# A change to a kernel

A Trainium2 kernel in Tile. Each change is traced through the code before it is run; then its result is given, and at the end why.

## The inputs

From the reference program:

~~~python
D_MODEL = 1024
BATCH = 1
SEQ = 1024
DEPTH = 1
DEC_BATCH = 8
DEC_SEQ = 1
PAST_LEN = 8192
PAGE_SIZE = 128
GLA_HEADS = 4
GLA_DK = D_MODEL // 2 // GLA_HEADS
GLA_DV = D_MODEL // GLA_HEADS
GLA_KEY_WIDTH = GLA_HEADS * GLA_DK
GLA_VAL_WIDTH = GLA_HEADS * GLA_DV
GATE_RANK = 16
GATE_TAU = 16.0
CHUNK = 64
POOL_WINDOWS = (2, 4, 8, 16)
POOL_GROUPS = 4
POOL_WIDTH = D_MODEL
POOL_GROUP_DIM = POOL_WIDTH // POOL_GROUPS
POOL_HIST = max(POOL_WINDOWS) - 1
N_MEM = 256
XA_HEADS = 4
XA_HEAD_DIM = D_MODEL // XA_HEADS
XA_WIDTH = XA_HEADS * XA_HEAD_DIM
N_BRANCH = 3
BRANCH_WIDTH = D_MODEL
EPS = 1e-6
SPLITS = (GLA_KEY_WIDTH, GLA_KEY_WIDTH, GLA_VAL_WIDTH, GLA_VAL_WIDTH, GATE_RANK,
          POOL_WIDTH, POOL_WIDTH, XA_WIDTH, XA_WIDTH, N_BRANCH * D_MODEL)
N_IN = sum(SPLITS)
kernel_name = 'gla_pool_xattn_hybrid_step'
_drawn_inputs = setup_inputs
def setup_inputs(seed: int = 0) -> dict:
    key = jax.random.key(seed)
    ks = jax.random.split(key, 24)
    f32 = jnp.float32
    nrm = lambda kk, shape, scale: jax.random.normal(kk, shape, f32) * scale
    return {
        'x_prompt': nrm(ks[0], (BATCH, SEQ, D_MODEL), 1.0),
        'x_sample': nrm(ks[1], (DEC_BATCH, DEC_SEQ, D_MODEL), 1.0),
        'mem_prompt': nrm(ks[2], (BATCH, N_MEM, D_MODEL), 1.0),
        'cache_mem_k': nrm(ks[3], (DEPTH, DEC_BATCH, N_MEM, XA_HEADS, XA_HEAD_DIM), 1.0),
        'cache_mem_v': nrm(ks[4], (DEPTH, DEC_BATCH, N_MEM, XA_HEADS, XA_HEAD_DIM), 1.0),
        'state_gla': nrm(ks[5], (DEPTH, DEC_BATCH, GLA_HEADS, GLA_DK, GLA_DV), 1.0),
        'state_pool': nrm(ks[6], (DEPTH, DEC_BATCH, POOL_HIST, POOL_WIDTH), 1.0),
        'w_in': nrm(ks[7], (DEPTH, D_MODEL, N_IN), D_MODEL ** -0.5),
        'w_a2': nrm(ks[8], (DEPTH, GATE_RANK, GLA_KEY_WIDTH), GATE_RANK ** -0.5),
        'b_a': nrm(ks[9], (DEPTH, GLA_KEY_WIDTH), 0.1),
        'gla_gain': 1.0 + nrm(ks[10], (DEPTH, GLA_VAL_WIDTH), 0.1),
        'pool_w': nrm(ks[11], (DEPTH, POOL_GROUPS, POOL_GROUP_DIM, POOL_GROUP_DIM), POOL_GROUP_DIM ** -0.5),
        'pool_scale': 1.0 + nrm(ks[12], (DEPTH, POOL_WIDTH), 0.1),
        'w_mk': nrm(ks[13], (DEPTH, D_MODEL, XA_WIDTH), D_MODEL ** -0.5),
        'w_mv': nrm(ks[14], (DEPTH, D_MODEL, XA_WIDTH), D_MODEL ** -0.5),
        'w_branch': nrm(ks[15], (DEPTH, N_BRANCH, BRANCH_WIDTH, D_MODEL), BRANCH_WIDTH ** -0.5),
        'w_out': nrm(ks[16], (DEPTH, D_MODEL, D_MODEL), D_MODEL ** -0.5),
        'norm_gain': 1.0 + nrm(ks[17], (DEPTH, D_MODEL), 0.1),
        'final_gain': 1.0 + nrm(ks[18], (D_MODEL,), 0.1),
    }
def setup_inputs(seed=0):
    import zlib
    import numpy as np
    out = dict(_drawn_inputs(seed))
    spreads = {}
    factors = {}
    for name, (base, spread) in spreads.items():
        noise = np.random.default_rng([zlib.crc32(name.encode()), seed]).standard_normal(out[name].shape)
        drawn = base * np.exp(spread * noise) if base else spread * noise
        out[name] = __import__('jax').numpy.asarray(drawn.astype(out[name].dtype))
    for name, factor in factors.items():
        out[name] = (out[name] * factor).astype(out[name].dtype)
    return out
~~~

## The kernel

This version passes the check below. Parts that the changes do not touch are left out, as marked.

~~~python
import math
from contextlib import ExitStack
import concourse.bass as bass
import concourse.tile as tile
from concourse import mybir
from concourse.masks import make_identity
from concourse._compat import with_exitstack
F32 = mybir.dt.float32
F32R = mybir.dt.float32r
I32 = mybir.dt.int32
U8 = mybir.dt.uint8
BF16 = mybir.dt.bfloat16
# ... lines 13 to 15 left out
P = 128
D = 1024
T = 1024
NS = 8
TT = T + NS
NK = D // P
NH = 4
DK = 128
DV = 256
NM = 256
EPS = 1e-6
TAU = 16.0
CH = ((0, 384), (384, 384), (768, 264))
HT = TT // 2
QT = HT // 2
CT = 256
GATE = 16
NE = 30
NR = 15
WORK_A, WORK_B = 497.6, 108.0
WINDOWS = (2, 4, 8, 16)
HIST = 15
# ... lines 38 to 44 stand in the diff
                 x_p, x_s, mem, ck, cv, st_gla, st_pool, w_in, w_a2, b_a, gla_gain,
                 pool_w, pool_scale, w_mk, w_mv, w_branch, w_out, norm_gain, final_gain,
                 y_p, y_s, o_mk, o_mv, o_gla_p, o_pool_p, o_gla_s, o_pool_s):
    nc = tc.nc
    x_p, x_s, mem = x_p[0], x_s[:, 0, :], mem[0]
    ck, cv, st_gla, st_pool = ck[0], cv[0], st_gla[0], st_pool[0]
    w_in, w_a2, b_a, gla_gain = w_in[0], w_a2[0], b_a[0], gla_gain[0]
    pool_w, pool_scale, w_mk, w_mv = pool_w[0], pool_scale[0], w_mk[0], w_mv[0]
    w_branch, w_out, norm_gain = w_branch[0], w_out[0], norm_gain[0]
    y_p, y_s = y_p[0], y_s[:, 0, :]
    o_mk, o_mv = (o[0, 0].rearrange("m h d -> m (h d)") for o in (o_mk, o_mv))
    o_gla_p, o_pool_p, o_gla_s, o_pool_s = o_gla_p[0, 0], o_pool_p[0, 0], o_gla_s[0], o_pool_s[0]
    nosync = mybir.DependencyInfo(mybir.DependencyClass.NoSync, mybir.DependencyReason.DATA)
    table = {"load": None, "others": [], "exps": [], "new": []}
    def exp_ln_table():
        load = nc.scalar.add_instruction(mybir.InstLoadActFuncSet(
            act_func_set_id=EXP_LN_SET, name=nc.get_next_instruction_name(), engine=nc.scalar.engine,
            ins=[], outs=[]))
        for i in table["others"]:
            tc.add_manual_dep(load.ins, i.ins.name, nosync, reason="table set")
        table["load"], table["others"] = load, []
    def act(out, x, func, **kw):
        i = nc.scalar.activation(out, x, func, **kw)
        if func in (AF.Sigmoid, AF.Silu):
            table["others"].append(i)
            for e in table["exps"]:
                tc.add_manual_dep(i.ins, e.ins.name, nosync, reason="table set")
        else:
            tc.add_manual_dep(i.ins, table["load"].ins.name, nosync, reason="table set")
            table["new"].append(i)
        return i
# ... lines 76 to 78 left out
    cp = ctx.enter_context(tc.tile_pool(name="cp", bufs=1))
    dr = ctx.enter_context(tc.tile_pool(name="dr", bufs=1, space=bass.MemoryType.DRAM))
    ep = ctx.enter_context(tc.tile_pool(name="ep", bufs=NE))
    wk = ctx.enter_context(tc.tile_pool(name="wk", bufs=1))
    ps = ctx.enter_context(tc.tile_pool(name="ps", bufs=1, space=bass.MemoryType.PSUM))
    ctx.enter_context(tc.manual_schedule(engines={nc.tensor.engine, nc.sync.engine}))
    def PX():
        return ps.tile([P, 512], F32, tag="px", name="px", bufs=6)
    def PZ():
        return ps.tile([P, 512], F32, tag="pz", name="pz", bufs=2)
    def shaped(t, shape):
# ... lines 90 to 93 left out
        elif len(shape) == 3:
            t = t.rearrange("p (a b c) -> p a b c", a=shape[0], b=shape[1])
        return t
    def E(shape, dt=F32, name="e"):
        return shaped(ep.tile([P, EW], dt, tag="e", name=name), shape)
    def R(shape, dt=F32, name="r"):
        return shaped(wk.tile([P, HT], dt, tag="ring", name=name, bufs=NR), shape)
    def V(shape, dt=F32, name="v"):
        return shaped(wk.tile([P, HT], dt, tag="own", name=name, bufs=4), shape)
    def WS(shape, name="ws"):
        return shaped(wk.tile([P, 512], F32, tag="ws", name=name, bufs=2), shape)
    def RAW(name):
        return wk.tile([P, 4, CT], F32, tag="raw", name=name, bufs=3)
    def W2(name, dt=F32R):
        return wk.tile([P, 4, P], dt, tag="w2", name=name, bufs=8)
    def Q(name):
        return wk.tile([P, QT], F32, tag="q", name=name, bufs=5)
    def tiny(w, name="t", bufs=7):
        return wk.tile([P, 16], F32, tag="t", name=name, bufs=bufs)[:, :w]
    ident = cp.tile([P, P], F32, name="ident")
    make_identity(nc, ident)
    smask = cp.tile([P, CT], U8, name="smask")
# ... lines 116 to 122 left out
    rows = R([P], name="rows")
    nc.vector.memset(rows, 0.0)
    def vectors():
        t = PX()
        nc.tensor.transpose(t[:, :32], rows[:32], ident[:32, :32])
        with tc.issue_after(last["r"].ins):
            nc.vector.tensor_copy(vec, t[:, :32])
    ngain, ggain, pscale, bav = vec[:, 0:8], vec[:, 8:16], vec[:, 16:24], vec[:, 24:28]
# ... lines 131 to 135 left out
    for g, w in enumerate(WINDOWS):
# ... lines 137 to 140 left out
    for g, w in enumerate(WINDOWS):
# ... lines 142 to 149 left out
    nc.vector.tensor_reduce(gm[:, 0:2], ident.rearrange("p (j e r) -> p e j r", j=4, e=2), axis=AX.XY, op=ALU.add)
    nc.vector.tensor_tensor(gm[:, 2:3], gm[:, 0:1], gm[:, 1:2], op=ALU.subtract)
    second_copy, copy_sign = gm[:, 1:2], gm[:, 2:3]
    ssq = cp.tile([P, 16], F32, name="ssq")
    nc.vector.memset(ssq, 1.0)
    smp = cp.tile([P, 32 * NS], F32, name="smp")
    brs = [cp.tile([P, NK, NS], F32, name=f"brs{n}") if n != 1 else smp[:, :NK * NS].rearrange("p (k b) -> p k b", k=NK)
           for n in range(3)]
    als = cp.tile([P, NS], F32, name="als")
    als_parts = cp.tile([P, NS], F32R, name="alsp")
    S_XQ, S_Q, S_K, S_V, S_U = 0, 8, 12, 16, 24
    def smp_of(j, n=1):
        return smp[:, NS * j:NS * (j + n)].rearrange("p (a b) -> p a b", a=n)
    def scratch(n, name, shape):
        return [dr.tile(list(shape), F32, name=f"{name}{i}") for i in range(n)]
# ... lines 165 to 171 stand in the diff
    w2_scr = scratch(NH, "w2s", (P, 2, P))
    q_scr, k_scr = (scratch(2, s, PAIR) for s in ("qsc", "ksc"))
    vt_scr = scratch(NH, "vtsc", (T, DV))
    u_scr, xq_raw = (scratch(4, s, PAIR) for s in ("usc", "xqsc"))
    mix_scr = [None if n == 0 else scratch(4, f"mixsc{n}_", (P, 2, T)) for n in range(3)]
    on_scr = scratch(NH, "onsc", (DV // 32, 32, 2, 4, 2, 64))
    m_scr = [scratch(4, f"msc{n}_", PAIR) for n in range(3)]
    br_scr = [scratch(4, f"brsc{n}_", PAIR) for n in range(3)]
    last = {}
    def split(dst_hi, dst_lo, src, scale=None):
        if scale is None:
            last["hi"] = nc.scalar.activation(dst_hi, src, AF.Copy)
            last["lo"] = nc.vector.tensor_tensor(dst_lo, src, dst_hi.bitcast(F32), op=ALU.subtract)
        else:
            nc.scalar.activation(dst_hi, src, AF.Copy, scale=scale)
            nc.vector.scalar_tensor_tensor(dst_lo, src, scale, dst_hi.bitcast(F32), op0=ALU.mult, op1=ALU.subtract)
    def split_r(src, shape, name, scale=None):
        hi, lo = R(shape, F32R, name + "h"), R(shape, F32R, name + "l")
        split(hi, lo, src, scale)
        return hi, lo
    def split_in(x, shape, name, scale=None):
        hi, lo = R(shape, F32R, name + "h"), x.bitcast(F32R)
        split(hi, lo, x, scale)
        return hi, lo
    def mm3(out, lh, ll, rh, rl, start, stop, more=False):
        nc.tensor.matmul(out, lhsT=lh, rhs=rh, start=start, stop=False, skip_group_check=more)
        nc.tensor.matmul(out, lhsT=lh, rhs=rl, start=False, stop=False, skip_group_check=more)
        nc.tensor.matmul(out, lhsT=ll, rhs=rh, start=False, stop=stop, skip_group_check=more)
    def rstd_of(ssq, inv_n, parts=P, more=None):
# ... lines 201 to 204 left out
        if more is None:
            nc.vector.tensor_scalar(v, ssq, inv_n, EPS, op0=ALU.mult, op1=ALU.add)
            act(r, v, AF.Ln)
        else:
            act(r, ssq, AF.Ln, scale=inv_n, bias=more)
            nc.vector.scalar_tensor_tensor(v, ssq, inv_n, more, op0=ALU.mult, op1=ALU.add)
        nc.vector.tensor_scalar(hv, v, -0.5, None, op0=ALU.mult)
        last["rr"] = act(r, r, AF.Exp, scale=-0.5)
        if n == 1:
            nc.vector.scalar_tensor_tensor(q, r, hv, r, op0=ALU.mult, op1=ALU.mult)
        else:
            nc.vector.tensor_tensor(q, r, r, op=ALU.mult)
            nc.vector.tensor_tensor(q, q, hv, op=ALU.mult)
        last["r"] = nc.vector.scalar_tensor_tensor(r, q, 1.5, r, op0=ALU.add, op1=ALU.mult)
        return r
    xs_t = E([D], name="xs")[:NS]
    x_t, memx = [], []
    def load_x(tb):
        x_t.append(E([D], name=f"x{tb}"))
        nc.sync.dma_start(out=x_t[tb], in_=x_p[tb * P:(tb + 1) * P, :])
    wa = R([NK, 32], name="wa")
# ... lines 226 to 228 left out
    ORDER = (2, 1, 0)
    class Pair:
        def __init__(self, src, dst, s0=None, gated=None, turned=False, branch=None):
            self.src, self.dst, self.s0, self.gated, self.raw = src, dst, s0, gated, [None, None]
            self.turned, self.branch = turned, branch
        def load(self, i, queue=nc.sync):
            raw = RAW("raw")
            queue.dma_start(out=raw, in_=self.src.rearrange("(k p) n -> p k n", p=P)[:, 4 * i:4 * i + 4])
            self.raw[i] = raw
        def operands(self):
            lo, hi = self.raw
            a11, a12, a21, a22 = lo[:, :, :P], hi[:, :, :P], lo[:, :, P:], hi[:, :, P:]
            def of(x, y, op, s=None):
                s = wk.tile([P, 4, P], F32, tag="ws", name="ws", bufs=2) if s is None else s
                nc.vector.tensor_tensor(s, x, y, op=op)
                return s
            def parts(src, name):
                h, l = W2(name + "h"), W2(name + "l")
                split(h, l, src)
                return h, l
            yield parts(a11, "a11")
            yield parts(a12, "a12")
            s1 = of(a21, a22, ALU.add)
            s2 = of(s1, a11, ALU.subtract)
            yield parts(s2, "s2")
            yield parts(s1, "s1")
            yield parts(of(a11, a21, ALU.subtract), "s3")
            yield parts(of(a12, s2, ALU.subtract, s2), "s4")
            yield parts(a22, "a22")
    def cols_of(off):
        return w_in[:, off:off + 2 * P]
    pairs = []
    for off, dst, s0, n in ((O_XQ, xq_raw, S_XQ, 4), (O_Q, q_scr, S_Q, 2), (O_K, k_scr, S_K, 2),
                            (O_V, vt_scr, S_V, 4), (O_U, u_scr, S_U, 4)):
        pairs += [Pair(cols_of(off + 2 * P * j), dst[j], s0=s0 + 2 * j, turned=off == O_V)
              for j in range(n)]
    for n in ORDER:
        pairs += [Pair(cols_of(O_M + n * D + 2 * P * j), m_scr[n][j]) for j in range(4)]
    for n, off in ((2, O_XG), (0, O_G), (1, O_PG)):
# ... lines 268 to 274 stand in the diff
    for i in range(NPAIR):
        seq += [(i, j) for j in range(1, 5)]
        if i + 1 < NPAIR:
            seq.append((i + 1, 0))
        seq += [(i, 5), (i, 6)]
    RIGHT = ("11", "21", "t2", "t1", "t3", "22", "t4")
    AHEAD = 3
    FIRST_ON_ACT = 4
    left, prep = {}, {"n": 0}
    def prepare(n):
        while prep["n"] < min(n + 1, len(seq)):
            i, j = seq[prep["n"]]
            p = pairs[i]
# ... lines 288 to 290 left out
            if (i, j) == (0, 1):
                pairs[1].load(0)
            if i + 1 < NPAIR and j in (1, 4) and i + 1 >= FIRST_ON_ACT:
                with tc.issue_after(last["hi"].ins):
                    pairs[i + 1].load(j // 4, nc.scalar)
            elif j == 4 and i + 1 < NPAIR:
                pairs[i + 1].load(1)
            elif j == 6 and i + 2 < FIRST_ON_ACT:
                pairs[i + 2].load(0)
            prep["n"] += 1
    memT, memT_done = [], []
    def mem_transposed():
        for k2 in range(NK // 2):
# ... lines 304 to 308 left out
            memT.append(R([2, NM], name="memT"))
            nc.vector.tensor_copy(memT[k2].rearrange("p j m -> p (j m)"), t)
    def mem_weights(n):
        h, o = divmod(n, 2)
        if n == 0:
            raw = [RAW("wm") for _ in range(2)]
            for i in range(2):
                nc.sync.dma_start(out=raw[i], in_=w_mk[i * 512:(i + 1) * 512, :DV].rearrange("(k p) n -> p k n", p=P))
            return [raw[i // 2][:, 2 * (i % 2):2 * (i % 2) + 2] for i in range(4)]
        raw = [R([2, DV], name="wm") for _ in range(4)]
        for i in range(4):
            nc.sync.dma_start(out=raw[i], in_=(w_mk, w_mv)[o][i * 256:(i + 1) * 256, h * DV:(h + 1) * DV]
                              .rearrange("(k p) n -> p k n", p=P))
        return raw
    def W2S(dt):
        return wk.tile([P, 2, P], dt, tag="w2s", name="w2s", bufs=1)
    gate = {}
    def gate_loads():
        for i in range(2):
            gate["w", i] = wk.tile([P, CT], F32, tag="st", name="w2r", bufs=2).rearrange("p (h n) -> p h n", h=2)
            for j in range(8):
                nc.gpsimd.dma_start(out=gate["w", i][16 * j:16 * j + GATE],
                                    in_=w_a2[:, i * CT:(i + 1) * CT].rearrange("r (h n) -> r h n", h=2))
    def gate_weights():
        for i in range(2):
            w = gate["w", i]
            hi = wk.tile([P, CT], F32R, tag="alc", name="w2h", bufs=2).rearrange("p (h n) -> p h n", h=2)
            split(hi, w.bitcast(F32R), w)
            for j, x in enumerate((hi.bitcast(F32), w)):
                for h in range(2):
                    nc.gpsimd.dma_start(out=w2_scr[2 * i + h][:, j], in_=x[:, h])
    def gate_inputs_load(i):
        for c in range(2):
            gate["al", i, c] = wk.tile([P, CT], F32, tag="st", name="alr", bufs=2)
            nc.sync.dma_start(out=gate["al", i, c], in_=al_scr[i][:, c * CT:(c + 1) * CT])
    def stacked(hi, x):
        nc.scalar.activation(hi, x, AF.Copy, scale=copy_sign)
        nc.gpsimd.tensor_scalar(x, x, second_copy, None, op0=ALU.mult)
        nc.gpsimd.tensor_tensor(hi, hi.bitcast(F32), x, op=ALU.add)
    def gate_inputs(i):
        if i == 0:
            stacked(als_parts, als)
        for c in range(2):
            hi = wk.tile([P, CT], F32R, tag="alc", name="alh", bufs=2)
            stacked(hi, gate["al", i, c])
            nc.gpsimd.dma_start(out=alp_scr[i][:, c * CT:(c + 1) * CT], in_=hi.bitcast(F32))
# ... lines 355 to 370 left out
    def mem_units():
# ... lines 372 to 375 left out
        for n in range(NH):
            h, o = divmod(n, 2)
            raw = loads.pop(0)
# ... lines 379 to 411 left out
        for n, (o, k) in enumerate(steps):
            gate_step(n)
            if k == 0:
                ts = [PZ() for _ in range(2)]
# ... lines 416 to 455 left out
    def quarter_transposed(g, h, on_act):
        for k2 in range(NK // 2):
# ... lines 458 to 465 left out
            c0 = (g % 2) * 256
            dst = h[k2][:, :, c0:c0 + 256]
            if k2 in on_act:
                for j in range(2):
                    with tc.issue_after(last["rr"].ins):
                        nc.scalar.activation(dst[:, j], t[:, j * 256:(j + 1) * 256], AF.Copy,
                                             scale=ngain[:, 2 * k2 + j:2 * k2 + j + 1])
# ... lines 473 to 495 left out
        hi, lo = (E([2, HT], F32R, name=f"o{name}{k}{j}") for j in range(2))
# ... lines 497 to 505 left out
    def operand_split(v, name):
        for x in turn.pop(("x", name)):
            wide = not isinstance(x, list)
            hi = E([2, HT], F32R, name=f"v{name}h")
            lo = x.bitcast(F32R) if wide else E([2, HT], F32R, name=f"v{name}l")
            with tc.issue_after(last["hi"].ins), tc.issue_after(last["lo"].ins):
                for y, h, l in [(x, hi, lo)] if wide else [(x[q], hi[:, q], lo[:, q]) for q in range(2)]:
                    split(h, l, y)
            ops.setdefault((v, name), []).append((hi, lo))
    def difference(x, y, out, name):
        with tc.issue_after(last["lo"].ins):
# ... lines 517 to 519 left out
    def turnover(i, j):
        for at, n in TURNS.items():
            v, step = 1 + list(TURNS).index(at), (i - at, j)
            if step == (-2, 3):
                block_loaded(n, "12", R)
                block_loaded(n, "11", R)
            elif step == (-1, 0):
                block_loaded(n, "22", R)
            elif step == (-2, 6):
                block_loaded(n, "21", V)
            elif step == (-1, 1):
                difference(turn["12"], turn["11"], turn["11"], "t1")
            elif step == (-1, 2):
                difference(turn["22"], turn["12"], turn["12"], "t3")
            elif step == (-1, 3):
                difference(turn["22"], turn["11"], turn["22"], "t2")
            elif step == (-1, 4):
                difference(turn["21"], turn["22"], turn["21"], "t4")
            elif step == (-1, 5):
                operand_loaded(n, "11")
            elif step == (0, 1):
                operand_split(v, "11")
            elif step == (0, 2):
                operand_loaded(n, "21")
            elif step == (0, 3):
                operand_split(v, "t2")
            elif step == (0, 4):
                operand_split(v, "21")
            elif step == (1, 0):
                operand_split(v, "t1")
            elif step == (0, 5):
                operand_split(v, "t3")
            elif step == (0, 6):
                operand_loaded(n, "22")
            elif step == (1, 1):
                operand_split(v, "22")
            elif step == (1, 2):
                operand_split(v, "t4")
    def version(i):
        return pairs[i].branch[0] + 1 if pairs[i].branch else 0
    def product(acc, n, start):
        i, j = seq[n]
        lh, ll = left[i, j]
        for c in range(2):
            for k in range(4):
                hi, lo = ops[version(i), RIGHT[j]][k // 2]
                rh, rl = (x[:, k % 2, c * QT:(c + 1) * QT] for x in (hi, lo))
                mm3(acc[c][:, :QT], lh[:, k, :], ll[:, k, :], rh, rl, start and k == 0, k == 3, not start)
            yield c
    def run_product(n):
        i, j = seq[n]
        p = pairs[i]
        def saved(acc, c, name):
            r = Q(name)
            nc.scalar.activation(r, acc[c][:, :QT], AF.Copy)
            return r
        def piece(t, h, c):
            return t[:, h, c * QT:(c + 1) * QT]
        def diagonal(x, e):
            if e == 0:
                return x[:, 0:16].rearrange("p (a b) -> p a b", b=4)[:, 0:4:3]
            return x[:, 4:12].rearrange("p (a b) -> p a b", b=4)
        def finish(t, e):
            rows = (slice(0, 4, 3), slice(1, 3))[e]
            if p.s0 is not None:
                nc.gpsimd.tensor_copy(diagonal(smp[:, NS * p.s0:], e), t[:, :, 512:HT])
            if p.gated:
                n, g = p.gated
                for i in range(2):
# ... lines 589 to 594 stand in the diff
                    else:
                        nc.vector.tensor_tensor(t[:, i, :512], t[:, i, :512], m, op=ALU.mult)
                ss = diagonal(brs[n].rearrange("p k b -> p (k b)")[:, 2 * NS * g:], e)
                nc.vector.tensor_tensor(t[:, :, 512:HT], t[:, :, 512:HT], ss, op=ALU.mult)
            if p.branch:
                for i, sg in enumerate(p.mix[e]):
                    nc.vector.tensor_tensor(t[:, i], t[:, i], sg, op=ALU.mult)
            if p.turned:
                for i in range(2):
                    ch, hf = divmod((0, 3, 1, 2)[2 * e + i], 2)
                    r = R([512], name="vt")
                    nc.vector.transpose(r, t[:, i, :512])
                    for q in range(4):
                        c0 = ch * P + 32 * q
# ... lines 609 to 615 stand in the diff
        def mixed(e):
            if p.gated:
                n, g = p.gated
                for i in range(2):
                    ch, hf = divmod((0, 3, 1, 2)[2 * e + i], 2)
                    src = (mix_scr[n][g][:, ch, 512 * hf:512 * hf + 512] if n else
                           on_scr[g][4 * ch:4 * ch + 4, :, hf].rearrange("b r q c x -> (b r) (q c x)"))
                    p.mix[e].append(loaded(src, [512], "mix"))
        def factors(e):
            if p.branch:
                o, n, g = p.branch
                for i in range(2):
                    row = (0, 3, 1, 2)[2 * e + i]
                    p.mix[e].append(loaded(m_scr[n][g][:, row], [HT], "sg"))
        def sigmoids(e):
            if p.branch:
                for sg in p.mix[e]:
                    with tc.issue_after(last["hi"].ins):
                        act(sg, sg, AF.Sigmoid)
        if j == 0:
            p.x = [PX() for _ in range(2)]
            p.r1, p.mix = [], ([], [])
            for c in product(p.x, n, True):
                p.r1.append(saved(p.x, c, "r1"))
                yield
        elif j == 1:
            y = [PX() for _ in range(2)]
            p.e1 = E([2, HT], name="c1")
            for c in product(y, n, True):
                nc.vector.tensor_tensor(piece(p.e1, 0, c), y[c][:, :QT], p.r1[c], op=ALU.add)
# ... lines 646 to 648 left out
        elif j == 2:
            p.r2 = []
            factors(0)
            for c in product(p.x, n, False):
                p.r2.append(saved(p.x, c, "r2"))
                yield
        elif j == 3:
            p.z = [PX() for _ in range(2)]
# ... lines 657 to 659 left out
        elif j == 4:
            sigmoids(0)
            for c in product(p.x, n, False):
                r3 = saved(p.x, c, "r3")
                nc.vector.tensor_tensor(piece(p.e1, 1, c), p.z[c][:, :QT], r3, op=ALU.add)
# ... lines 665 to 668 left out
        elif j == 5:
            p.e2 = E([2, HT], name="c2")
            mixed(1)
            factors(1)
            for c in product(p.z, n, False):
                nc.vector.tensor_tensor(piece(p.e2, 0, c), p.z[c][:, :QT], p.r2[c], op=ALU.add)
# ... lines 675 to 677 left out
        else:
            sigmoids(1)
            for c in product(p.x, n, False):
                dst = piece(p.e2, 1, c)
                if p.gated:
                    act(dst, p.x[c][:, :QT], AF.Silu)
                else:
                    nc.scalar.activation(dst, p.x[c][:, :QT], AF.Copy)
# ... lines 686 to 688 left out
    def chunk_of(scr, c):
        return scr[:, c // 2:4:2, (c % 2) * CT:(c % 2 + 1) * CT]
    def mix_chunk(n, h, c):
        return mix_scr[n][h][:, :, c * CT:(c + 1) * CT]
    def loaded(src, shape, name, alloc=None):
        t = (alloc or R)(shape, name=name)
        nc.sync.dma_start(out=t, in_=src)
        return t
# ... lines 697 to 715 left out
    def cross_scores(h, c):
# ... lines 717 to 719 left out
        for j in range(2):
            for i in range(2):
                cs = slice(j * P, (j + 1) * P)
# ... lines 723 to 741 left out
    def cross_values(h, c):
# ... lines 743 to 746 left out
        for i in range(2):
            cs = slice(i * P, (i + 1) * P)
# ... lines 749 to 772 left out
    def cross_sample(h):
        sc = wk.tile([P, 16], F32, tag="sc", name="sc", bufs=2)
        for b in range(NS):
            kcs, qb = cross["kc", h, b // 2]
            kc = kcs[b % 2]
            for a in range(2):
                nc.vector.tensor_tensor_reduce(kc[:, a, :], kc[:, a, :], qb[b % 2],
                                               scale=1.0, scalar=0.0, op0=ALU.mult, op1=ALU.add,
# ... lines 781 to 808 left out
        cs = R([2, DV], name="cs")
# ... lines 810 to 899 left out
        act(z, z, AF.Exp, scale=-1.0)
# ... lines 901 to 912 left out
    def gla_gates(h, c):
# ... lines 914 to 921 left out
        bl = b.rearrange("p (c e t) -> p c e t", e=2, t=64)[:, :, :, 63]
        dec = wk.tile([P, 4], F32, tag="dec", name="dec", bufs=3)
        d2 = dec.rearrange("p (c e) -> p c e", e=2)
        act(d2, bl, AF.Exp, scale=1.0 / TAU)
# ... lines 926 to 934 left out
        act(z, b, AF.Exp, scale=1.0 / TAU, bias=lnq_c)
# ... lines 936 to 939 left out
        act(z, b, AF.Exp, scale=-1.0 / TAU)
# ... lines 941 to 943 left out
        act(z, z, AF.Exp, scale=1.0 / TAU)
        nc.vector.tensor_tensor(k, k, z, op=ALU.mult)
        gla["g", h, c] = kq, kiqi, decp
    def gla_within(h, pr):
        c, cs = pr // 2, slice((pr % 2) * P, (pr % 2 + 1) * P)
        kq, kiqi, _ = gla["g", h, c]
# ... lines 950 to 960 left out
    def gla_recur(h, pr):
        c, cs = pr // 2, slice((pr % 2) * P, (pr % 2 + 1) * P)
        hi, lo = gla["w", h, pr]
        vh, vl = (x[:, pr % 2] for x in gla["vs", h, c])
        _, kiqi, decp = gla["g", h, c]
        st = gla.get(("st", h))
# ... lines 967 to 972 left out
        s2 = wk.tile([P, DV], F32, tag="st", name="st", bufs=2)
# ... lines 974 to 983 left out
        on, sq = gla["o", h, c]
# ... lines 985 to 994 left out
    def gla_out(h, c):
        on, _ = gla["o", h, c]
# ... lines 997 to 1008 left out
    def gla_sample(h):
# ... lines 1010 to 1018 left out
        act(dec, m, AF.Exp, scale=1.0 / TAU)
        nc.vector.tensor_scalar(qm[:, :, 0], smp_of(S_Q + h)[:, 0], DK ** -0.5, None, op0=ALU.mult)
        yield 2
        ks = smp_of(S_K + h)[:, 0]
        def fetch(b0):
            s0 = loaded(st_gla[b0:b0 + 2, h].rearrange("b k v -> k b v"), [2, DV], "s0", V)
            vb = V([2, DV], name="vb")
            nc.sync.dma_start(out=vb, in_=v_scr[h][b0:b0 + 2].partition_broadcast(P))
            return s0, vb
# ... lines 1028 to 1107 left out
    def pool_steps():
        def group_fetch(g):
            raw = loaded(pool_w[g].rearrange("(k p) n -> p k n", p=P), [2, DV], "pwr", V)
# ... lines 1111 to 1114 left out
        for g, w in enumerate(WINDOWS):
            raw, hist = fetched
# ... lines 1117 to 1134 left out
            def rows(c):
                c0 = (c % 2) * CT
                for i in range(2):
                    u = R([HALO + CT], name="u")
                    row = 2 * i + c // 2
# ... lines 1140 to 1168 left out
            def mixed(c):
# ... lines 1170 to 1172 left out
                for i in range(2):
                    cs = slice(i * P, (i + 1) * P)
# ... lines 1175 to 1231 left out
    def emit(n, ahead=AHEAD):
        prepare(n + ahead)
        if seq[n] == (27, 0):
            streams[0].rest()
            other_table()
        elif seq[n] == (36, 0):
            streams[1].rest()
        for _ in run_product(n):
            fill()
    for a in range(2):
        memx.append(E([D], name=f"memx{a}"))
# ... lines 1243 to 1245 left out
    for n, src in ((0, norm_gain), (8, gla_gain), (16, pool_scale), (24, b_a)):
        nc.gpsimd.dma_start(out=rows[n:n + src.shape[0] // P], in_=src.rearrange("(k p) -> k p", p=P))
    small_loads()
    for tb in range(4):
        load_x(tb)
    next(memory)
    pairs[0].load(0)
    for tb in range(4, 8):
        load_x(tb)
    pairs[0].load(1)
# ... lines 1256 to 1268 left out
    ts = PZ()
    for k in range(NK):
        nc.tensor.transpose(ts[:, k * NS:(k + 1) * NS], xs_t[:, k * P:(k + 1) * P], ident[:NS, :NS])
    tss = brs[0].rearrange("p k b -> p (k b)")
    nc.vector.tensor_copy(tss, ts[:, :64])
    sample_columns(tss, 0, hA)
    operand("11", 0, hA[0])
    with tc.issue_after(last["hi"].ins), tc.issue_after(last["lo"].ins):
        prepare(0)
    with tc.issue_after(last["hi"].ins), tc.issue_after(last["lo"].ins):
        operand("11", 1, hA[1])
    next(memory)
    emit(0, 0)
    for k in range(2):
        operand("21", k, hA[k + 2])
    with tc.issue_after(last["hi"].ins), tc.issue_after(last["lo"].ins):
# ... lines 1285 to 1291 left out
    with tc.issue_after(last["al"].ins):
        nc.gpsimd.dma_start(out=o_pool_s[:, 0:HIST - 1, :], in_=st_pool[:, 1:HIST, :])
    emit(1, 0)
# ... lines 1295 to 1299 left out
    for k in range(2):
        nc.vector.tensor_tensor(hA[k], hB[k], hA[k], op=ALU.subtract)
        t2.append(E([2, HT], name="t2"))
# ... lines 1303 to 1305 left out
    next(memory)
    for k in range(2):
        operand("t1", k, hA[k])
    emit(2, 1)
    next(memory)
    for k in range(2):
        nc.vector.tensor_tensor(hB[k], hB[k + 2], hB[k], op=ALU.subtract)
        operand("t3", k, hB[k])
    emit(3, 1)
    next(memory)
    for k in range(2):
        operand("22", k, hB[k + 2])
    emit(4)
# ... lines 1319 to 1417 stand in the diff
        for k in range(4 * g, 4 * g + 4, 2):
            w = E([2, 512], name="wos")
            nc.sync.dma_start(out=w, in_=w_out[k * P:(k + 2) * P, 512 * hf:512 * hf + 512].rearrange("(k p) n -> p k n", p=P))
# ... lines 1421 to 1427 stand in the diff
    ORDERS = ((0, 1, 8, 2, 3, 4, 9, 5, 6, 7), (0, 1, 8, 2, 3, 9, 4, 5, 6, 7))
    rows_, sums = {}, {}
    def row_block(t, tb, hf, a, b, ks):
        c0 = (tb // 4) * HT + (tb % 4) * P
        for k in ks:
# ... lines 1433 to 1441 stand in the diff
            m = P if tb < 8 else NS
            if tb >= 8:
                if tb == 8:
                    ts = PX()
                for j in range(4):
                    nc.tensor.matmul(ts[32 * j:32 * j + 32], lhsT=mgs[:, 4 * (tb - 8) + j], rhs=own.pop(0),
                                     start=tb == 8, stop=tb == 9)
                if 2 * hf + tb < 11:
                    own_weights(2 * hf + tb - 7)
                if tb == 8:
                    continue
                tb = 8
            if hf == 0:
                x = (E([D], name="y") if tb < 8 else RAW("ys").rearrange("p a b -> p (a b)"))[:m]
                nc.sync.dma_start(out=x, in_=x_p[tb * P:(tb + 1) * P] if tb < 8 else x_s)
                rows_[tb], sums[tb] = x, smp[:m, 64 + 4 * tb:68 + 4 * tb]
            x, sq = rows_[tb], sums[tb]
            end = hf and tb == 7
            ends = [256, 512] if end else [512]
            if end:
                yl = RAW("yl").rearrange("p a b -> p (a b)")
                nc.vector.tensor_tensor(yl[:, :512], x[:, :512], fg[:, :512], op=ALU.mult)
            n, a = hf, 0
# ... lines 1465 to 1471 stand in the diff
                nc.scalar.activation(t[:m, :b - a], x[:, cs], AF.Square, accum_out=sq[:, n:n + 1])
                if end:
                    nc.vector.tensor_tensor(yl[:, cs], x[:, cs], fg[:, cs], op=ALU.mult)
                    if a == 0:
                        so_far = tiny(1, "sf")
                        nc.vector.tensor_tensor(so_far, sq[:, 0:1], sq[:, 1:2], op=ALU.add)
                        nc.vector.tensor_scalar(so_far, so_far, 1.0 / D, EPS, op0=ALU.mult, op1=ALU.add)
                n, a = n + 1, b
            if hf == 0:
                continue
            dst = y_p[tb * P:(tb + 1) * P] if tb < 8 else y_s
            if end:
                r = rstd_of(sq[:, 2:3], 1.0 / D, more=so_far)
                nc.vector.tensor_scalar(yl[:, :640], yl[:, :640], r, None, op0=ALU.mult)
                nc.sync.dma_start(out=dst[:, :640], in_=yl[:, :640])
                nc.scalar.activation(yl[:, 640:], yl[:, 640:], AF.Copy, scale=r)
                nc.scalar.dma_start(out=dst[:, 640:], in_=yl[:, 640:])
                continue
            nc.vector.tensor_tensor(sq[:, 0:1], sq[:, 0:1], sq[:, 1:2], op=ALU.add)
            r = rstd_of(sq[:, 0:1], 1.0 / D, m)
            for h2 in range(2):
                hs = slice(h2 * 512, (h2 + 1) * 512)
                nc.vector.scalar_tensor_tensor(x[:, hs], x[:, hs], r, fg[:m, hs], op0=ALU.mult, op1=ALU.mult)
                nc.sync.dma_start(out=dst[:, hs], in_=x[:, hs])
_INS = ['x_prompt', 'x_sample', 'mem_prompt', 'cache_mem_k', 'cache_mem_v', 'state_gla', 'state_pool',
        'w_in', 'w_a2', 'b_a', 'gla_gain', 'pool_w', 'pool_scale', 'w_mk', 'w_mv', 'w_branch', 'w_out',
# ... lines 1498 to 1502 left out
def kernel(**inputs):
# ... lines 1504 to 1510 left out
    for name in _INS:
        a = _np.ascontiguousarray(inputs[name])
        arrays[f"in_{name}_dram"] = a
        args.append(nc.dram_tensor(f"in_{name}_dram", a.shape, _mybir.dt.from_np(a.dtype), kind="ExternalInput").ap())
    for i, (shape, dtype) in enumerate(_OUTS):
        dt = _mybir.dt.from_np(_np.dtype(dtype))
        args.append(nc.dram_tensor(f"out_{i}_dram", shape, dt, kind="ExternalOutput").ap())
# ... lines 1518 to 1520 left out
    return tuple(r.results[0][f"out_{i}_dram"] for i in range(len(_OUTS)))
~~~

## The check

Each version is built for the chip and then run in the instruction-level simulator with its race detector on. The run must end, and the outputs must be finite and agree with the reference within bounds. A version can fail by a data race, a semaphore race, a deadlock, NaN or inf, wrong values, a read of memory that it has not written, or a refusal by the build. The simulator fills memory that was never written with NaN and refuses most reads of bytes that still belong to an earlier tile. Tile gives a tile its slot at its first write; tiles of one tag take their slots in the order in which the code first writes them, while other ready work may be reordered; a deadlock over slots is found when the kernel is built.

## Change 1, to the kernel above

~~~diff
--- before.py
+++ after.py
@@ -38,7 +38,7 @@
 O_Q, O_K, O_V, O_G, O_A, O_U, O_PG, O_XQ, O_XG, O_M = (
     0, 512, 1024, 2048, 3072, 3088, 4112, 5136, 6160, 7184)
 EW = 1032
-NBR = 2
+NBR = 3
 EXP_LN_SET = 6
 @with_exitstack
 def trunk_kernel(ctx: ExitStack, tc: tile.TileContext,
@@ -165,7 +165,7 @@
     PAIR = (P, 4, HT)
     xq_scr, v_scr = scratch(NH, "xqs", (NS, 256)), scratch(NH, "vs", (NS, 256))
     pt_scr = scratch(4 * NH, "pts", (8, 32, 4, 64))
-    acc_scr = [scratch(4, f"acc{n}_", PAIR) for n in range(2)]
+    acc_scr = scratch(4, "acc", PAIR)
     mkv_scr = [scratch(NH, f"mkvs{o}", (P, 2, DV)) for o in range(2)]
     al_scr = scratch(2, "als", (P, HT))
     alp_scr = scratch(2, "alps", (P, 512))
@@ -268,7 +268,7 @@
         pairs += [Pair(cols_of(off + 2 * P * j), br_scr[n][j], gated=(n, j)) for j in range(4)]
     pairs.append(pairs.pop(27))
     for o, n in enumerate(ORDER[:NBR]):
-        pairs += [Pair(w_branch[n][:, 2 * P * j:2 * P * (j + 1)], acc_scr[o][j], branch=(o, n, j)) for j in range(4)]
+        pairs += [Pair(w_branch[n][:, 2 * P * j:2 * P * (j + 1)], acc_scr[j], branch=(o, n, j)) for j in range(4)]
     NPAIR = len(pairs)
     TURNS = {39 + 4 * o: ORDER[o] for o in range(NBR)}
     seq = [(0, 0)]
@@ -589,6 +589,8 @@
                     ch, hf = divmod((0, 3, 1, 2)[2 * e + i], 2)
                     m = p.mix[e][i]
                     if n == 0:
+                        with tc.issue_after(last["hi"].ins):
+                            nc.scalar.activation(m, m, AF.Copy, scale=ggain[:, 2 * g + ch:2 * g + ch + 1])
                         x = m.rearrange("p (q w k) -> p w q k", q=4, w=4)
                         y = t[:, i, :512].rearrange("p (w q k) -> p w q k", q=4, w=4)
                         nc.vector.tensor_tensor(y, y, x, op=ALU.mult)
@@ -609,7 +611,10 @@
                         nc.gpsimd.dma_start(out=p.dst[512 * hf:512 * hf + 512, c0:c0 + 32].rearrange("(t r) c -> r t c", r=32),
                                             in_=r[32 * q:32 * q + 32].rearrange("r (t c) -> r t c", c=32))
                 return
-            nc.gpsimd.dma_start(out=p.dst[:, rows, :], in_=t)
+            if p.branch and p.branch[0]:
+                nc.gpsimd.dma_start(out=p.dst[:, rows, :], in_=t, accum_op=ALU.add)
+            else:
+                nc.gpsimd.dma_start(out=p.dst[:, rows, :], in_=t)
         def gate(t, h):
             if p.gated:
                 act(t[:, h], t[:, h], AF.Silu)
@@ -1319,99 +1324,55 @@
     for k in range(2):
         nc.vector.tensor_tensor(hA[k + 2], hA[k + 2], t2[k], op=ALU.subtract)
         operand("t4", k, hA[k + 2])
-    def branch_k(n, k):
-        hi, lo = E([2, HT], F32R, name=f"bh{n}"), E([2, HT], F32R, name=f"bl{n}")
-        for hf in range(2):
-            row = br_scr[n][k // 2][:, 2 * (k % 2) + hf]
-            raw = loaded(row[:, :512], [512], "brr")
-            split(hi[:, hf, :512], lo[:, hf, :512], raw, None if n else ggain[:, k:k + 1])
-        nc.sync.dma_start(out=brs[n][:, k].rearrange("p (h b) -> p h b", h=2),
-                          in_=br_scr[n][k // 2][:, 2 * (k % 2):2 * (k % 2) + 2, 512:HT])
-        split(hi[:, :, 512:HT], lo[:, :, 512:HT], brs[n][:, k].rearrange("p (h b) -> p h b", h=2))
-        return hi.rearrange("p h t -> p (h t)"), lo.rearrange("p h t -> p (h t)")
-    units = [(o, ORDER[o], d) for o in range(NBR, 3) for d in range(NK)]
-    inputs = {}
-    def fetch(u):
-        o, n, d = units[u]
-        raw = RAW("wbr").rearrange("p a b -> p (a b)").rearrange("p (k n) -> p k n", k=NK)
-        nc.sync.dma_start(out=raw, in_=w_branch[n][:, d * P:(d + 1) * P].rearrange("(k p) n -> p k n", p=P))
-        w = []
-        for i in range(2):
-            h, l = W2("wbh"), W2("wbl")
-            split(h, l, raw[:, 4 * i:4 * i + 4])
-            w.append((h, l))
-        sig = E([TT], name="sig")
-        nc.sync.dma_start(out=sig.rearrange("p (h t) -> p h t", h=2), in_=m_scr[n][d // 2][:, 2 * (d % 2):2 * (d % 2) + 2])
-        acc = E([TT], name="acc")
-        nc.sync.dma_start(out=acc.rearrange("p (h t) -> p h t", h=2),
-                          in_=acc_scr[o - 1][d // 2][:, 2 * (d % 2):2 * (d % 2) + 2])
-        more = [loaded(acc_scr[0][d // 2][:, 2 * (d % 2) + q], [HT], "acm") for q in range(2)] if NBR == 2 else []
-        inputs[u] = w, sig, acc, more
-    br = []
-    for n in range(5, len(seq)):
-        for _ in range({7: 2, 5: 1, 4: 1, 3: 1, 2: 1, 1: 1}.get(len(seq) - n, 0)):
-            br.append(branch_k(ORDER[NBR], len(br)))
-        if n == len(seq) - 2:
-            fetch(0)
-        emit(n)
-        turnover(*seq[n])
-    br.append(branch_k(ORDER[NBR], 7))
-    mg, late = [None] * NK, []
+    mg, mgx, wo = {}, {}, {}
+    def merged_loaded(d):
+        mgx[d] = E([2, HT], name=f"mg{d}l")
+        nc.sync.dma_start(out=mgx[d], in_=acc_scr[d // 2][:, 2 * (d % 2):2 * (d % 2) + 2])
+    def merged_split(d):
+        x, hi = mgx[d], E([2, HT], F32R, name=f"mg{d}h")
+        with tc.issue_after(last["hi"].ins), tc.issue_after(last["lo"].ins):
+            nc.vector.tensor_copy(mgs[:, d, :NS].rearrange("p (h b) -> p h b", h=2), x[:, :, 512:HT])
+            split(hi, x.bitcast(F32R), x)
+        mg[d] = tuple(y.rearrange("p h t -> p (h t)") for y in (hi, x.bitcast(F32R)))
+    def w_out_loaded(k, hf):
+        if hf and k < 4:
+            hi, x = W2("woh").rearrange("p a b -> p (a b)"), W2("wol", F32).rearrange("p a b -> p (a b)")
+        elif hf:
+            hi, x = (ep.tile([P, 512], dt, tag="e", name="woe") for dt in (F32R, F32))
+        else:
+            tag, bufs = ("own", 4) if k < 2 else ("ring", NR)
+            hi, x = (wk.tile([P, 512], dt, tag=tag, name="wo", bufs=bufs) for dt in (F32R, F32))
+        nc.sync.dma_start(out=x, in_=w_out[k * P:(k + 1) * P, 512 * hf:512 * hf + 512])
+        wo[k, hf] = hi, x
+    def w_out_split(k, hf):
+        hi, x = wo[k, hf]
+        with tc.issue_after(last["hi"].ins), tc.issue_after(last["lo"].ins):
+            split(hi, x.bitcast(F32R), x)
+        wo[k, hf] = hi, x.bitcast(F32R)
     mgs = R([NK, 32], name="mgs")
     for k in range(0, NK, 4):
         nc.gpsimd.memset(mgs[:, k:k + 4], 0.0)
-    def mg_split(d, s):
-        hi, lo = E([TT], F32R, name=f"mg{d}h"), E([TT], F32R, name=f"mg{d}l")
-        split(hi, lo, s)
-        mg[d] = hi, lo
-        nc.gpsimd.tensor_copy(mgs[:, d, :NS].rearrange("p (h b) -> p h b", h=2),
-                              s.rearrange("p (h t) -> p h t", h=2)[:, :, 512:HT])
-    wo = {}
-    def w_out_unit(k, hf):
-        raw = loaded(w_out[k * P:(k + 1) * P, 512 * hf:512 * hf + 512], [512], "wor", WS)
-        if hf and k < 4:
-            hi, lo = (W2("wo").rearrange("p a b -> p (a b)") for _ in range(2))
-        elif hf:
-            e = E([2, 512], F32R, name="woe")
-            hi, lo = e[:, 0], e[:, 1]
-        elif k < 2:
-            hi, lo = V([512], F32R, "woh"), V([512], F32R, "wol")
-        else:
-            hi, lo = R([512], F32R, "woh"), R([512], F32R, "wol")
-        split(hi, lo, raw)
-        wo[k, hf] = hi, lo
-    for u, (o, n, d) in enumerate(units):
-        if d == 0 and o > NBR:
-            br = [branch_k(n, k) for k in range(NK)]
-        if u + 1 < len(units):
-            fetch(u + 1)
-        w, sig, acc, more = inputs.pop(u)
-        act(sig, sig, AF.Sigmoid)
-        for q, x in enumerate(more):
-            nc.vector.tensor_tensor(acc[:, q * HT:(q + 1) * HT], acc[:, q * HT:(q + 1) * HT], x, op=ALU.add)
-        ts = [PX() for _ in CH]
-        for k in range(NK):
-            lh, ll = (x[:, k % 4, :] for x in w[k // 4])
-            for t, (c0, cw) in zip(ts, CH):
-                mm3(t[:, :cw], lh, ll, br[k][0][:, c0:c0 + cw], br[k][1][:, c0:c0 + cw], k == 0, k == NK - 1)
-        for t, (c0, cw) in zip(ts, CH):
-            cs = slice(c0, c0 + cw)
-            nc.vector.tensor_tensor(sig[:, cs], t[:, :cw], sig[:, cs], op=ALU.mult)
-            nc.vector.tensor_tensor(sig[:, cs], acc[:, cs], sig[:, cs], op=ALU.add)
-        if o < 2:
-            nc.gpsimd.dma_start(out=acc_scr[o][d // 2][:, 2 * (d % 2):2 * (d % 2) + 2],
-                                in_=sig.rearrange("p (h t) -> p h t", h=2))
-        else:
-            if d < 5:
-                mg_split(d, sig)
-            else:
-                late.append((d, sig))
-            if d >= 2:
-                w_out_unit(d - 2, 0)
-    w_out_unit(6, 0)
-    w_out_unit(7, 0)
-    for d, s in late:
-        mg_split(d, s)
+    def closing(i, j):
+        at = seq.index((i, j)) - seq.index((49, 0))
+        if 0 <= at < 8:
+            w_out_loaded(at, 0)
+        if 2 <= at < 10:
+            w_out_split(at - 2, 0)
+        if (i, j) == (50, 6):
+            merged_loaded(0)
+            merged_loaded(1)
+        elif i == 51 and j in (2, 3):
+            merged_loaded(2 * j - 2)
+            merged_loaded(2 * j - 1)
+        if i == 51 and j in (2, 3, 4):
+            merged_split(2 * j - 4)
+            merged_split(2 * j - 3)
+    for n in range(5, len(seq)):
+        emit(n)
+        turnover(*seq[n])
+        closing(*seq[n])
+    for d in range(6, NK):
+        merged_loaded(d)
     own = []
     def own_weights(i):
         hf, g = divmod(i, 2)
@@ -1421,7 +1382,13 @@
             own.extend([w[:, 0], w[:, 1]])
     own_weights(0)
     for k in range(NK):
-        w_out_unit(k, 1)
+        w_out_loaded(k, 1)
+    for k in range(4):
+        w_out_split(k, 1)
+    for d in range(6, NK):
+        merged_split(d)
+    for k in range(4, NK):
+        w_out_split(k, 1)
     exp_ln_table()
     fg = RAW("fg").rearrange("p a b -> p (a b)")
     nc.sync.dma_start(out=fg, in_=final_gain.partition_broadcast(P))
@@ -1433,9 +1400,9 @@
             wh, wl = (w[:, a:b] for w in wo[k, hf])
             th, tl = (y[:, c0:c0 + P] for y in mg[k])
             mm3(t[:, :b - a], th, tl, wh, wl, k == 0, k == NK - 1)
-    begun = [PX() for _ in range(2)]
-    for ks in (range(5), range(5, NK)):
-        for tb in range(2):
+    begun = [PX() for _ in range(6)]
+    for ks in (range(6), range(6, NK)):
+        for tb in range(6):
             row_block(begun[tb], tb, 0, 0, 512, ks)
     for hf, order in enumerate(ORDERS):
         for tb in order:
@@ -1465,7 +1432,7 @@
             for b in ends:
                 t = ts if tb == 8 else begun.pop(0) if begun else PX()
                 cs = slice(512 * hf + a, 512 * hf + b)
-                if tb < 8 and (hf or tb > 1):
+                if tb < 8 and (hf or tb > 5):
                     row_block(t, tb, hf, a, b, range(NK))
                 for j in range(4 if tb == 8 else 1):
                     nc.vector.tensor_tensor(x[:, cs], t[32 * j:32 * j + m, :b - a], x[:, cs], op=ALU.add)
~~~

### Trace

1. The hunks, in order.
   - `NBR = 3` lengthens `pairs`, `TURNS` and `seq`.
   - `acc_scr` becomes one set of four DRAM tiles instead of two sets.
   - The branch pairs all target `acc_scr[j]`.
   - `finish` gains a ScalarE scale of `m` by `ggain` when `n == 0`.
   - The output DMA gains `accum_op=ALU.add` for `branch[0]` of 1 and 2.
   - The third branch's `units` loop is replaced by `merged_loaded`/`merged_split` (tag "e") and `w_out_loaded`/`w_out_split` (tags "own", "ring", "w2", "e"). `mgs` moves ahead of the main loop.
   - The hf=1 `w_out` loads and splits are reordered.
   - `begun` grows from 2 to 6 PSUM tiles, with the matching `tb > 5`.

2. Indices. The lists give 4+2+2+4+4 = 16 pairs, 12 O_M pairs and 12 gated pairs, so 40. The pop of index 27 puts the last O_M pair at 39. Branch pairs are 40 to 51, so `NPAIR` is 52. `TURNS` is {39: 2, 43: 1, 47: 0}, and branch 0 runs in pairs 48 to 51. `version` gives 3 there, and `v = 1 + list(TURNS).index(47)` is 3 as well. The names agree.

3. Is the gla gain still applied exactly once? The removed `branch_k` scaled columns 0 to 511 by `ggain[:, k:k+1]` for n = 0 and left the sample columns unscaled. Now `m` of pair g, half ch is scaled by column `2 * g + ch`. The source rows `on_scr[g][4 * ch:4 * ch + 4]` flattened as `(b r)` give 128 features of that half, so the column matches. Sample columns go through `brs[n]`, unscaled as before. The operand is a [P, 1] pointer scale, which ScalarE takes. That suspicion closes.

4. Accumulating DMA. Pair 40+j writes rows 0,3 and 1,2 of `acc_scr[j]` plainly; pairs 44+j and 48+j add. The DMA is issued from `nc.gpsimd`, and the Trainium skill's DMA page allows accumulation only there. That page also warns that an accumulate must wait for the earlier DMA's semaphore, since issue order on one queue does not order completion. `acc_scr` is a pool tile, so the write-after-write is one of the dependencies for which Tile generates semaphores. No race shows in the printed lines.

5. Do the merged reads follow their writers? `merged_loaded(0)` and `(1)` come at (50,6) and read `acc_scr[0]`, last written by pair 48. At (51,2) they read `acc_scr[1]`, from pair 49; at (51,3) `acc_scr[2]`, from pair 50, whose step (50,6) precedes (51,1) in `seq`. `acc_scr[3]` is read after the loop. All four are in order.

6. Tag "own", 4 slots. `closing` starts at (49,0), and its trips run (49,0), (48,5), (48,6), (49,1), (49,2), (49,3), (49,4), (50,0), (49,5), (49,6). k = 0 and 1 take hi and x from "own": 4 tiles. The previous holders, block "21" of turn 47, are last read by `operand_split(v, "t4")` at (48,2), before (49,0). They fit.

7. Tag "ring", 15 slots. k = 2 to 7 hold 12, and `mgs` holds 1 from the start, so 2 remain. `factors(0)` takes two at j = 2 and `factors(1)` two at j = 5; their release hangs on `finish`, whose calls are left out. If each set is finished at j = 4 and j = 6, two suffice. The streams' ring use is also largely left out, so the earlier peak with `mgs` resident cannot be formed here. This stays open and carries no weight.

8. Tag "e", 30 slots, during pairs 50 and 51. One version's operands are 7 names × 2 entries × hi and lo = 28. After (51,0) and (50,6), "11" is consumed: 24 operands, `mg0l` and `mg1l`, and `c2` make 27. After (51,2), 16 operands remain, with 4 merged x, 2 hi and `c1`: 23. The main loop's end is not the tight place.

9. Tag "e" in the closing part. Who holds slots once `own_weights(0)` has been written?
   - `mg[d]`: `mgx[d]` and `hi` for d = 0 to 7, 16 tiles. `row_block` reads `mg[k]` for every row block in both halves, so none leaves before hf=1 is nearly done.
   - `hi, x = (ep.tile([P, 512], dt, tag="e", name="woe") for dt in (F32R, F32))` for k = 4 to 7 and hf = 1: 2 tiles each, 8 in all. Each is half a slot wide, but tiles of one tag share the 30 slots, so each occupies a whole one. The only matmuls that read them are those of hf=1.
   
   That is 24 fixed tiles. The removed code used one `E([2, 512], F32R, name="woe")` per k, with hi and lo in its halves: 4 tiles, 20 fixed.

10. Row loop, hf=0, order (0, 1, 8, 2, 3, 4, 9, 5, 6, 7). Each tb < 8 takes `E([D], name="y")`, kept in `rows_[tb]` until hf=1 (for tb < 7, until its output DMA). `own_weights` takes two `wos` tiles each call.
   - tb 0 and 1: 24 + 2 `wos` + 2 y = 28.
   - tb 8: `own_weights(1)` loads two more as the first two are consumed by `own.pop(0)`: 28.
   - tb 2 and 3: 30.
   - tb 4: the y4 load needs a slot. It can come from the second `wos` pair, which the PE reads at tb 9. Those matmuls do not read y4, and rows 4 and 5 already sit in `begun`, so this wait may clear, leaving 24 + 5 = 29.
   - tb 9: `2 * hf + tb < 11` is 9 < 11, so `own_weights(2)` loads two tiles: 31.

11. Can the 31st tile ever get a slot? The `wos` loads are on `nc.sync`, and `manual_schedule` lists the sync and tensor engines, so both keep code order. `mg` and `woe` are freed only by hf=1 matmuls. The new `wos` tiles themselves are read at hf=1, tb 8. A y tile is freed by `nc.sync.dma_start(out=dst[:, hs], in_=x[:, hs])` at hf=1, behind the blocked load in the same queue. The `mg` tiles need every hf=1 row block; the last rows' PSUM tiles need earlier ones drained through VectorE adds into y5, y6 and y7, whose loads also stand behind the blocked DMA. PSUM tag "px" has six slots, so the PE cannot run past them.

12. Could `woe` be freed first? Its last readers include the hf=1 block of tb 7, at the end of the order; the same chain holds it. Even without `wos`, 24 + 8 y = 32 exceeds 30. With the old 20 the peak is 20 + 8 + 2 = 30, exactly `NE`, which confirms the count.

13. Remaining place: `begun` takes all six "px" tiles; rows 0 and 1 free theirs before `ts = PX()` at tb 8. With `ks` of `range(6)` then `range(6, NK)`, each accumulation starts at k = 0 and stops at k = 7, in a bank of its own. No fault there.

14. Weighing. The excess in tag "e" does not depend on timing: 34 tiles are wanted at the end of hf=0 against 30 slots, and every release lies behind the blocked sync DMA. The open ring question would fail the same way. The forecast is a slot deadlock found when the kernel is built, before any value can be compared.

Verdict before the run: it deadlocks (chance of passing: 5 in 100).

### Result

The version deadlocked.

~~~text
DeadlockException: Deadlock detected!
Tile y_18693 (needed by I-18694, InstDMACopy from kernel.py::1423) is waiting for a slot of tag 'e' of pool 'ep' (bufs=30); all of that tag's slots are held by mg0h_18281, mg0l_18201, mg1h_18285, mg1l_18203, mg2h_18323, mg2l_18277, mg3h_18327, mg3l_18279, mg4h_18366, mg4l_18319, mg5h_18370, mg5l_18321, mg6h_18476, mg6l_18436, mg7h_18480, mg7l_18438, woe_18456, woe_18457, woe_18459, woe_18460, woe_18462, woe_18463, woe_18465, woe_18466, y_18645, y_18649, y_18662, y_18666, y_18670, y_18689.
If the tiles on a line above must be live at the same time, raise bufs= for their tag or give some of them another tag.
  line 1485, in kernel: with _tile.TileContext(nc) as tc:
~~~

## Trying a fix

Steps 9 and 12 found it. The message's tag 'e' holders are 16 `mg` tiles, 8 `woe` and 6 `y`: all 30, and y_18693 waits. Packing each `woe` pair into one `E([2, 512])` tile drops 8 to 4 and keeps the early loads.

~~~diff
--- before.py
+++ after.py
@@ -1339,5 +1339,6 @@
             hi, x = W2("woh").rearrange("p a b -> p (a b)"), W2("wol", F32).rearrange("p a b -> p (a b)")
         elif hf:
-            hi, x = (ep.tile([P, 512], dt, tag="e", name="woe") for dt in (F32R, F32))
+            e = E([2, 512], name="woe")
+            hi, x = e[:, 0].bitcast(F32R), e[:, 1]
         else:
             tag, bufs = ("own", 4) if k < 2 else ("ring", NR)
~~~

Sixteen `mg`, four `woe`, eight `y` and two `wos` tiles make 30, exactly the slots, so every y load of the first half can start. There is no spare slot. The new risk is a float32 tile whose first half is bitcast for the rounded write; `x.bitcast(F32R)` already does the like elsewhere. The tag "ring" peak and the accumulating DMA have yet to be seen in a completed run, but the build got past their slots. Chance of passing: 87 in 100.

The patched version was refused by the build.

~~~text
DOES NOT COMPILE: [INTERNAL_ERROR] [NCC_INLA001] Unhandled exception with message: === BIR verification failed ===
Reason: Instruction output is consumed by FP32r matmult I-18498 but is not rounded to FP32r
Instruction: I-17585
Opcode: DMACopy
Instruction Source: (DMACopy: I-17585)Source Kernel "kernel:"File "kernel.py",line 1346
Output index: 0
Argument AP:
Access Pattern: [[512,128],[1,512]]
Offset: 0
Memory Location: {wo_17584}@SB<0,221344>(128x2048)#Internal DebugInfo: <wo_17584||[128, 512]>
[cut]
~~~

### A second try, on top of the first

The slot deadlock is gone, and a fault it hid shows. The printed part of the message, cut at the end, says that DMACopy I-17585 at line 1346 wrote wo_17584, [128, 512], and that FP32r matmult I-18498 consumes that output unrounded. The line is the load in `w_out_loaded`; `w_out_split` later writes `x.bitcast(F32R)` over the same bytes, and the matmul takes them as `wl`. The build still ties the DMA to the matmul. A repair must give matmuls tiles that only `split` writes. Tag "ws" can hold the raw rows, two at a time, as the removed `w_out_unit` did. `merged_loaded` has the same form, so its low part gets its own tile too.

~~~diff
--- before.py
+++ after.py
@@ -1330,25 +1330,25 @@
         nc.sync.dma_start(out=mgx[d], in_=acc_scr[d // 2][:, 2 * (d % 2):2 * (d % 2) + 2])
     def merged_split(d):
-        x, hi = mgx[d], E([2, HT], F32R, name=f"mg{d}h")
+        x, hi, lo = mgx[d], E([2, HT], F32R, name=f"mg{d}h"), E([2, HT], F32R, name=f"mg{d}o")
         with tc.issue_after(last["hi"].ins), tc.issue_after(last["lo"].ins):
             nc.vector.tensor_copy(mgs[:, d, :NS].rearrange("p (h b) -> p h b", h=2), x[:, :, 512:HT])
-            split(hi, x.bitcast(F32R), x)
-        mg[d] = tuple(y.rearrange("p h t -> p (h t)") for y in (hi, x.bitcast(F32R)))
+            split(hi, lo, x)
+        mg[d] = tuple(y.rearrange("p h t -> p (h t)") for y in (hi, lo))
     def w_out_loaded(k, hf):
+        wo[k, hf] = loaded(w_out[k * P:(k + 1) * P, 512 * hf:512 * hf + 512], [512], "wor", WS)
+    def w_out_split(k, hf):
+        x = wo[k, hf]
         if hf and k < 4:
-            hi, x = W2("woh").rearrange("p a b -> p (a b)"), W2("wol", F32).rearrange("p a b -> p (a b)")
+            hi, lo = (W2("wo").rearrange("p a b -> p (a b)") for _ in range(2))
         elif hf:
-            e = E([2, 512], name="woe")
-            hi, x = e[:, 0].bitcast(F32R), e[:, 1]
+            e = E([2, 512], F32R, name="woe")
+            hi, lo = e[:, 0], e[:, 1]
+        elif k < 2:
+            hi, lo = V([512], F32R, "woh"), V([512], F32R, "wol")
         else:
-            tag, bufs = ("own", 4) if k < 2 else ("ring", NR)
-            hi, x = (wk.tile([P, 512], dt, tag=tag, name="wo", bufs=bufs) for dt in (F32R, F32))
-        nc.sync.dma_start(out=x, in_=w_out[k * P:(k + 1) * P, 512 * hf:512 * hf + 512])
-        wo[k, hf] = hi, x
-    def w_out_split(k, hf):
-        hi, x = wo[k, hf]
+            hi, lo = R([512], F32R, "woh"), R([512], F32R, "wol")
         with tc.issue_after(last["hi"].ins), tc.issue_after(last["lo"].ins):
-            split(hi, x.bitcast(F32R), x)
-        wo[k, hf] = hi, x.bitcast(F32R)
+            split(hi, lo, x)
+        wo[k, hf] = hi, lo
     mgs = R([NK, 32], name="mgs")
     for k in range(0, NK, 4):
@@ -1356,8 +1356,8 @@
     def closing(i, j):
         at = seq.index((i, j)) - seq.index((49, 0))
-        if 0 <= at < 8:
-            w_out_loaded(at, 0)
-        if 2 <= at < 10:
-            w_out_split(at - 2, 0)
+        steps = (2, 3, 4, 5, 6, 7, 9, 10)
+        if at in steps:
+            w_out_loaded(steps.index(at), 0)
+            w_out_split(steps.index(at), 0)
         if (i, j) == (50, 6):
             merged_loaded(0)
~~~

No matmul operand among these is now written by a DMA. Tag "ws" has two slots; steps 1 and 8 are skipped because `s1` and `s2` hold both there. In tag "e" the raw merged tiles leave after their splits: about 25 live during pair 51, and the final 16 + 4 + 2 + 8 stays 30. The risks are an unseen use of a slot, and wrong values or a race never yet reached. Chance of passing: 77 in 100.

The patched version passed the check.

The pass shows the build now accepts both the slots and the rounding, with values within bounds; the patched version was not run on a chip. It cures the deadlock. It gives up the in-place splits and the steps 0 and 1 start: `w_out` rows now wait for two "ws" slots. "A repair must give matmuls tiles that only `split` writes" is too strong: `operand_split` rewrites wide tiles in place and hands them to matmuls. The lines that load those tiles are left out, so why the build accepts them and refused `wo` is not shown.

## Why change 1 failed

Tiles of one tag share its `bufs` slots whatever their size. The first message bears it out: eight half-width `woe` tiles hold eight of the 30 slots. Before the change both halves of a split shared one `woe` tile. The second rule is the build's: an FP32r matmul operand must be rounded, and a DMA write can fail this even where `split` later rewrites it. Before the change, `WS` held the raw rows apart from the split tiles.

On a chip. The build stops while the instructions are being ordered, so no program exists and nothing reaches a chip.

The trace in hindsight. The first fault was reached: step 9 found the eight tiles, and step 12's "24 + 8 y = 32 exceeds 30" decides.

Step 10's "own_weights(2) loads two tiles: 31" as the stopping point, and step 11's "the PE cannot run past them", are false. While the second `wos` load waits, tb 5, 6, 7 and the first-half `ts` (its `ys` load follows the `wos` loads) can keep four "px" tiles. Second-half 0 and 1 take the other two and can be drained, since y0 and y1 are loaded. The second-half `ts` then gets a tile, so the first `wos` can be read and freed before the second is written.

Step 11 also put y5 among loads that "stand behind the blocked DMA"; six `y` tiles are held, and the seventh waits. Step 14's "34 tiles are wanted" counts two `wos` already gone.

Step 7 rested on left-out lines. The build's reaching the row loop settles its ring doubt.

The trace counted the slots of `w_out_loaded` but did not ask whether the build would accept its DMA-written float32 tile as an FP32r operand. That second fault showed only in the first try. The patched version removes both.

To carry over. When a split pair that shared one pool tile becomes two tiles of the same tag, recount the tag in slots, not bytes, at its longest-lived point. Then follow which in-order queue holds each release, since another engine may run ahead and free some tiles first. Where a split now writes in place, also ask whether the build accepts the tile as a rounded operand.
